# Gated linear recurrence block followed by a sliding-window attention block

A Trainium2 kernel in raw Bass, and a series of changes to it. Each change is traced through the code, then its result is given.

The kernel runs two layers over 2112 columns: projections with a short convolution and a gated recurrence, then projections with attention over a window of 128 keys. The projections go in 6 tiles of 352 columns, the recurrence in 8 tiles of 264, and attention in one sample tile of 2 units followed by 8 prompt tiles of 8 units each. Each large product takes, for each block of 128 rows, three matmuls over high and low parts of weights and inputs, accumulated in a PSUM bank. In attention the tensor engine makes scores, transposes and value products, the vector engine takes maxima, normalises and gates, the scalar engine copies `bank[4]` out of PSUM, and the GpSimd engine makes low parts. Every engine has its own program, with units lagged by one or two steps, and counting semaphores order the accesses of different engines to the shared buffers.

## The inputs

The reference program's inputs, by name, type and shape:

~~~text
x_prompt: float32 [1, 2048, 1024]
x_sample: float32 [1, 64, 1024]
state_conv: float32 [1, 1, 3, 1024]
state_rglru: float32 [1, 1, 1024]
cache_k_win: float32 [1, 128, 2, 64]
cache_v_win: float32 [1, 128, 2, 64]
norm_a: float32 [1, 1024]
w_in_a: float32 [1, 1024, 2048]
conv_w: float32 [1, 4, 1024]
conv_b: float32 [1, 1024]
w_gate_x: float32 [1, 4, 256, 256]
b_gate_x: float32 [1, 1024]
w_gate_a: float32 [1, 4, 256, 256]
b_gate_a: float32 [1, 1024]
lru_lambda: float32 [1, 1024]
w_out_a: float32 [1, 1024, 1024]
norm_kv: float32 [1024]
w_kv: float32 [1024, 256]
k_norm: float32 [64]
norm_b: float32 [1, 1024]
w_in_b: float32 [1, 1024, 2048]
q_norm: float32 [1, 64]
sinks: float32 [1, 16]
w_out_b: float32 [1, 1024, 1024]
~~~

## The kernel

This version passes the check below. Parts that the changes do not touch are left out, as marked.

~~~python
from contextlib import ExitStack
import concourse.bass as bass
from concourse import mybir
from concourse.alu_op_type import AluOpType as ALU
F32 = mybir.dt.float32
F32R = mybir.dt.float32r
ACT = mybir.ActivationFunctionType
AX = mybir.AxisListType
P = 128
D = 1024
NB = D // P
SAMPLE = 64
PROMPT = 2048
TOTAL = SAMPLE + PROMPT
WINDOW = 128
CHUNK = 64
HEAD = 64
CONV = 4
HALO = CONV - 1
EPS = 1e-6
PT = 352
PN = TOTAL // PT
RT = 264
RN = TOTAL // RT
AT = 256
AN = PROMPT // AT
NG = 4
SLOTS_A, SLOTS_B, SLOTS_C = 8, 6, 2
UNITS_IN_A, UNITS_GATE, UNITS_KV, UNITS_OUT_A = 16, 4, 2, 8
U_A1 = 0
U_GATE = U_A1 + UNITS_IN_A
U_KV = U_GATE + UNITS_GATE
U_OUT_A = U_KV + UNITS_KV
U_B1 = U_OUT_A + UNITS_OUT_A
U_OUT_B = U_B1 + 16
UNITS = U_OUT_B + 8
class Parts:
    pass
def need(eng, sem, value):
    if isinstance(value, int) and value <= 0:
        return
    eng.wait_ge(sem, value)
# ... lines 43 to 50 left out
def known(s, low, high):
    return low <= s <= high if isinstance(s, int) else True
def cols(start, n):
    return bass.ds(start, n)
def build(nc, A):
    stack = ExitStack()
    with stack:
        def sem(name):
            return stack.enter_context(nc.semaphore(name))
        def sems(name, n):
            return [sem(f"{name}{i}") for i in range(n)]
        def tensors(where):
            def sb(name, shape, dt=F32):
                return where.enter_context(nc.sbuf_tensor(name, shape, dt))
            return sb
# ... lines 66 to 85 left out
        banks = [stack.enter_context(nc.psum_tensor(f"bank{i}", [P, 512], F32)) for i in range(4, 8)]
        s_banks = stack.enter_context(nc.psum_tensor("s_banks", [P, 4, 512], F32))
        bank = [s_banks[:, i, :] for i in range(4)] + [b[:, :] for b in banks]
        N_CONST = 3
        G_A, G_KV, G_B, B_X, B_A, LAM, CB, H0, KN, QN = range(10)
        CW = 10
# ... lines 92 to 222 left out
        with ExitStack() as own:
# ... lines 224 to 236 left out
            m.rden = b("m_rden", [P, 2, 4])
            used = (4 * NB + 4) * (AT + SAMPLE) + 512 + 7 * 8
            b("m_gap", [P, 2 * SLOTS_B * D - used])
            m.q = [b(f"m_q{i}", [P, AT // CHUNK, NB, CHUNK]) for i in range(2)]
            m.k = [b(f"m_k{i}", [P, 2, WINDOW + AT]) for i in range(2)]
            m.vt = [b(f"m_vt{i}", [P, WINDOW + AT]) for i in range(2)]
            m.v = [b(f"m_v{i}", [P, 5, P]) for i in range(2)]
            m.p = b("m_p", [P, 2, 4, 192])
            m.sg = [b(f"m_sg{i}", [P, NB, AT]) for i in range(2)]
            m.pt_b = b("m_pt_b", [P, 512])
            m.y = b("m_y", [P, 2, 4, CHUNK])
        m.sg_loaded = sems("m_sg_loaded", 2)
        m.tile_loaded = sems("m_tile_loaded", 2)
        m.xres_loaded, m.stored = sems("m_xres_loaded", 2), sems("m_stored", 2)
        m.k_scaled = sem("m_k_scaled")
        m.s_done = sem("m_s_done")
        m.max_done = sem("m_max_done")
        m.nm_done = sem("m_nm_done")
# ... lines 255 to 268 left out
        m.va_done = sem("m_va_done")
        m.vb_done = sem("m_vb_done")
        m.out_done = sem("m_out_done")
        m.added = sem("m_added")
        m.p_zero = sem("m_p_zero")
        m.v_zero = sem("m_v_zero")
        three = ((0, 0), (0, 1), (1, 0))
        def nothing(s, j):
            pass
        def load_input(eng, m, s, blk):
            nx = m.x.shape[1]
            need(eng, m.x_lo, NB * s + blk + 1 - nx)
            need(eng, m.sq_done, NB * s + blk + 1 - nx)
            eng.dma_start(m.x[:, blk % nx, :], m.source.rearrange("(b p) t -> p b t", p=P)[:, blk, cols(s * PT, PT)])\
               .then_inc(m.x_loaded[blk % nx], 16)
        def high_input(eng, m, s, par, blk):
# ... lines 285 to 288 left out
            nc.scalar.activation(m.hi[par][:, blk, :], m.x[:, blk % nx, :], ACT.Copy,
                                 scale=vec[:, m.gain, blk:blk + 1]).then_inc(m.x_hi, 1)
            need(eng, m.sq_added, n)
            nc.scalar.activation(m.sq[:, 0, :], m.x[:, blk % nx, :], ACT.Square).then_inc(m.sq_done, 1)
        def low_input(eng, m, s, par, blk):
            nx, n = m.x.shape[1], NB * s + blk
            eng.wait_ge(m.x_hi, n + 1)
            nc.vector.scalar_tensor_tensor(out=m.lo[par][:, blk, :], in0=m.x[:, blk % nx, :],
                                           scalar=vec[:, m.gain, blk:blk + 1], in1=m.hi[par][:, blk, :].bitcast(F32),
                                           op0=ALU.mult, op1=ALU.subtract).then_inc(m.x_lo, 1)
            eng.wait_ge(m.sq_done, n + 1)
            if blk == 0:
                need(eng, m.ms_done, s)
                nc.vector.tensor_copy(m.acc[:, 0, :], m.sq[:, 0, :]).then_inc(m.sq_added, 1)
            else:
                eng.wait_ge(m.sq_added, n)
                nc.vector.tensor_tensor(m.acc[:, 0, :], m.acc[:, 0, :], m.sq[:, 0, :], ALU.add)\
                  .then_inc(m.sq_added, 1)
        def run_project(eng, m, body):
            if m.first_weights:
# ... lines 309 to 315 left out
            def body(s, par):
                for j in range(2 * NB):
                    if isinstance(s, int) and s == PN and j in starts:
                        starts[j]()
                    if known(s, 0, PN - 1) and j < NB:
                        load_input(eng, m, s, j)
                    if known(s, 1, PN):
                        t = s - 1
                        if j >= NB:
                            eng.wait_ge(m.silu_done, NB * t + j - NB + 1)
                        elif m.heads:
                            eng.wait_ge(m.q_normed, NB * t + j + 1)
                        else:
                            eng.wait_ge(m.conv_done, NB * t + j + 1)
                        dst = m.dst[j // NB].rearrange("(b p) t -> p b t", p=P)
                        eng.dma_start(dst[:, j % NB, cols(t * PT, PT)], m.out[:, place(j), :])\
                           .then_inc(m.stored[place(j)], 16)
# ... lines 333 to 335 left out
        def project_scalar(eng, m, after):
            def body(s, par):
                t = s - 1
                if known(s, 1, PN):
                    eng.wait_ge(m.ms_done, t + 1)
                    need(eng, m.evacuated, 2 * NB * t)
                    nc.scalar.activation(m.std[:, :], m.sum_bank[:, 0:PT], ACT.Sqrt, scale=1.0 / D,
                                         bias=eps[:, 0:1]).then_inc(m.std_done, 1)
                for j in range(2 * NB):
                    if known(s, 1, PN):
                        if m.heads and j < NB:
                            eng.wait_ge(m.evacuated, 2 * NB * t + j + 1)
                            need(eng, m.qms_done, NB * t + j - 1)
                            nc.scalar.activation(m.q2[:, j % 2, :], m.q[:, j % 4, :], ACT.Square)\
                              .then_inc(m.q2_done, 1)
                    blk = input_place(s, j)
                    if blk is not None:
                        if m.heads and blk == 0 and isinstance(s, int) and s == 1:
                            eng.wait_ge(recurrent_stored, 1)
                        high_input(eng, m, s, par, blk)
                    if known(s, 1, PN):
                        if m.heads and 2 <= j < NB + 2:
                            q = j - 2
                            eng.wait_ge(m.qms_done, NB * t + q + 1)
                            need(eng, m.q_normed, NB * t + q)
                            nc.scalar.activation(m.qstd[:, :], bank[5 + q % 2][:, 0:PT], ACT.Sqrt,
                                                 scale=1.0 / HEAD, bias=eps[:, 0:1]).then_inc(m.qstd_done, 1)
                        if j >= NB:
                            eng.wait_ge(m.evacuated, 2 * NB * t + j + 1)
                            nc.scalar.activation(m.out[:, place(j), :], m.out[:, place(j), :], ACT.Silu)\
                              .then_inc(m.silu_done, 1)
                    unit = project_unit(m, s, j)
                    if unit:
                        high_part(eng, *unit)
                    after(s, j)
            run_project(eng, m, body)
        LW_TERMS = 8
        LW_STEPS = 5 + 2 * LW_TERMS + 4
# ... lines 374 to 412 left out
            def body(s, par):
                t = s - 1
                if known(s, 1, PN):
                    eng.wait_ge(m.std_done, t + 1)
                    nc.vector.reciprocal(m.std[:, :], m.std[:, :]).then_inc(m.rstd_done, 1)
                for j in range(2 * NB):
                    if known(s, 1, PN):
                        eng.wait_ge(m.rstd_done, t + 1)
                        eng.wait_ge(m.proj_done, 2 * NB * t + j + 1)
                        if m.heads and NB <= j < NB + 3:
                            norm_head(t, j - 3)
                        if j >= NB:
                            need(eng, m.stored[place(j)], stored_before(t, j))
                            dst = m.out[:, place(j), :]
                        elif m.heads:
                            dst = m.q[:, j % 4, :]
                        else:
                            branch(s, t, j)
                            continue_input(s, par, j)
                            continue
                        if m.heads and j < NB:
                            need(eng, m.q_normed, NB * t + j - 3)
                        nc.vector.tensor_tensor(dst, m.banks[j % 4][:, 0:PT], m.std[:, :], ALU.mult)\
                          .then_inc(m.evacuated, 1)
                        if m.heads and 3 <= j < NB:
                            norm_head(t, j - 3)
                    continue_input(s, par, j)
# ... lines 440 to 480 left out
        def project_tensor(eng, m, after):
# ... lines 482 to 486 left out
            def body(s, par):
                if not known(s, 1, PN):
                    return
                t, tp = s - 1, 1 - par
                for j in range(2 * NB):
                    eng.wait_ge(w_split, m.unit + j + 1)
                    need(eng, m.evacuated, 2 * NB * t + j - 3)
                    w = slot_of(m.unit + j)
                    for n, (kt, (pw, px)) in enumerate((kt, q) for kt in range(NB) for q in three):
                        if j == 0 and n % 3 == 0:
                            eng.wait_ge(m.x_lo, NB * t + kt + 1)
                        x = (m.hi, m.lo)[px][tp]
                        mm = nc.tensor.matmul(m.banks[j % 4][:, 0:PT], w[pw][:, kt * P:(kt + 1) * P], x[:, kt, :],
                                              start=(n == 0), stop=(n == 3 * NB - 1))
                    mm.then_inc(m.proj_done, 1)
                    if j == 0:
                        eng.wait_ge(m.sq_added, NB * (t + 1))
                        need(eng, m.std_done, t)
                        nc.tensor.matmul(m.sum_bank[:, 0:PT], ones[:, :], m.acc[:, 0, :], start=True, stop=True)\
                          .then_inc(m.ms_done, 1)
                    after(s, j)
                    if m.heads and 2 <= j < NB + 2:
                        head_sum(t, j - 2)
            run_project(eng, m, body)
        VECTOR_UNITS = 4
# ... lines 512 to 514 left out
        SLOTS_IN_B = (list(range(UNITS_GATE)) + list(range(UNITS_GATE + UNITS_KV, SLOTS_A + SLOTS_B))
                      + list(range(UNITS_GATE, UNITS_GATE + UNITS_KV)) + [SLOTS_A + SLOTS_B, SLOTS_A + SLOTS_B + 1])
        SLOTS_OUT_B = [k for k in SLOTS_IN_B if k < SLOTS_A]
        def slot_of(u):
# ... lines 519 to 522 left out
            return slot(SLOTS_IN_B[u - U_B1], b1.extra) if u < U_OUT_B else slot(SLOTS_OUT_B[u - U_OUT_B])
        def high_part(eng, u, freed=None, count=0):
            eng.wait_ge(raw_loaded[u % 2], 16 * (u // 2 + 1))
            if freed is not None:
                eng.wait_ge(freed, count)
            nc.scalar.activation(slot_of(u)[0], raw[:, u % 2, :], ACT.Copy).then_inc(w_high, 1)
        def low_part(eng, ops, u):
            high, low = slot_of(u)
# ... lines 531 to 578 left out
        x_src = A["xT"].rearrange("(b p) t -> p b t", p=P)
        x1_dst = A["x1"].rearrange("(b p) t -> p b t", p=P)
        conv0 = A["conv0"].rearrange("(b p) t -> p b t", p=P)
        def back_pair(s, g):
            t, pair, lag = (s - 1, g - 2, 1) if g >= 2 else (s - 2, g + 2, 2)
            return (t, 2 * pair) if known(s, lag, RN - 1 + lag) else None
        EARLY = {(PN, 9): 0, (PN, 13): 1}
        def run_recurrent(eng, turn, last, after=None):
            def body(s, par):
                for g in range(NG):
                    if not (isinstance(s, int) and s == 0 and g < len(EARLY)):
                        turn(s, par, g)
                    if after:
                        after(s, g)
            run_steps(eng, 2, RN - 2, last, body)
        def ahead(s, par, g):
            if g < NG - 1:
                return (s, g + 1) if known(s, 0, RN - 1) else None
            return (s + 1, 0) if known(s, 0, RN - 2) else None
# ... lines 598 to 600 left out
        def lagged(s, par, g, d):
            if g >= d:
                return (s, par, g - d) if known(s, 0, RN - 1) else None
            return (s - 1, 1 - par, g - d + NG) if known(s, 1, RN) else None
        def recurrent_sync(eng):
# ... lines 606 to 614 left out
            def load_x(pair, q):
# ... lines 616 to 618 left out
                need(eng, r.x1_low, NB * t + blk - 1)
                eng.dma_start(r.x1[:, q, :], x_src[:, blk, cols(t * RT, RT)]).then_inc(r.x_loaded[q], 16)
            def store_x1(pair, q):
                t, blk = pair[0], pair[1] + q
                eng.wait_ge(r.resid_done, NB * t + blk + 1)
                eng.dma_start(x1_dst[:, blk, cols(t * RT, RT)], r.x1[:, q, :]).then_inc(r.x1_stored[q], 16)
            def body(s, par):
                for g in range(NG):
# ... lines 627 to 652 left out
                    if isinstance(s, int) and (s, g) == (RN, 2):
                        eng.wait_ge(r.y_low, NG * RN)
                        for stored in r.x1_stored:
                            eng.wait_ge(stored, 16 * NB)
# ... lines 657 to 676 left out
            for state, name in ((halo_sample, "conv_sample"), (halo, "conv_prompt")):
                eng.dma_start(A[name].rearrange("(b p) t -> p b t", p=P), state[:, :, :]).then_inc(misc_stored, 16)
            eng.wait_ge(r.h_kept, NG * RN)
            eng.dma_start(A["h_prompt"], h_last[:, :]).then_inc(misc_stored, 16)
            eng.dma_start(A["h_sample"], h_sample[:, :]).then_inc(misc_stored, 16)
# ... lines 682 to 687 left out
        def recurrent_vector(eng):
            def high(s, g):
                n, q = NG * s + g, g % 2
                eng.wait_ge(r.xc_loaded[g], 16 * (s + 1))
                need(eng, r.gates_done, 4 * (n - 1))
                nc.vector.tensor_copy(r.xc_hi[:, q, :, :], r.xc[:, g, :, :]).then_inc(r.xc_high, 1)
            def one_minus(s, par, g):
                n, q = NG * s + g, g % 2
                eng.wait_ge(r.a2_done, n + 1)
                nc.vector.scalar_tensor_tensor(out=r.th[:, q, :, :], in0=r.tr[:, q, :, :], scalar=1.0,
                                               in1=r.th[:, q, :, :], op0=ALU.add, op1=ALU.mult).then_inc(r.m2_done, 1)
            def gated_input(s, par, g):
                n, q = NG * s + g, g % 2
                eng.wait_ge(r.gates_read, 4 * n + 4)
                nc.vector.scalar_tensor_tensor(out=r.ti[:, q, :, :], in0=r.ti[:, q, :, :], scalar=1.0,
# ... lines 703 to 729 left out
            def residual(pair, q):
                t, blk = pair[0], pair[1] + q
                mth = NB * t + blk
                eng.wait_ge(r.out_done, mth + 1)
                eng.wait_ge(r.x_loaded[q], 16 * (NB // 2 * t + blk // 2 + 1))
                nc.vector.tensor_tensor(r.x1[:, q, :], bank[4 + q][:, 0:RT], r.x1[:, q, :], ALU.add)\
                  .then_inc(r.resid_done, 1)
                eng.wait_ge(r.resid_done, mth + 1)
                need(eng, r.kv_mm, mth - 1)
                nc.vector.tensor_scalar(r.x1_hi[:, q, :], r.x1[:, q, :], vec[:, G_KV, blk:blk + 1], None, ALU.mult)\
                  .then_inc(r.x1_high, 1)
                need(eng, r.sq_added, mth - 1)
                nc.vector.tensor_tensor(r.sq[:, q, :], r.x1[:, q, :], r.x1[:, q, :], ALU.mult).then_inc(r.sq_done, 1)
                eng.wait_ge(r.x1_high, mth + 1)
                nc.vector.scalar_tensor_tensor(out=r.x1_lo[:, q, :], in0=r.x1[:, q, :],
                                               scalar=vec[:, G_KV, blk:blk + 1], in1=r.x1_hi[:, q, :].bitcast(F32),
                                               op0=ALU.mult, op1=ALU.subtract).then_inc(r.x1_low, 1)
            def add_square(pair, q):
                t, blk = pair[0], pair[1] + q
                mth = NB * t + blk
                eng.wait_ge(r.sq_done, mth + 1)
                if blk == 0:
                    need(eng, r.ms_done, t)
                    nc.vector.tensor_copy(r.acc[:, :], r.sq[:, q, :]).then_inc(r.sq_added, 1)
                else:
                    eng.wait_ge(r.sq_added, mth)
                    nc.vector.tensor_tensor(r.acc[:, :], r.acc[:, :], r.sq[:, q, :], ALU.add).then_inc(r.sq_added, 1)
            def tail_read(t):
                eng.wait_ge(r.std_done, t + 1)
                need(eng, r.kv_read, 2 * t)
                nc.vector.reciprocal(r.rstd[:, :], r.std[:, :]).then_inc(r.rstd_done, 1)
                eng.wait_ge(r.rstd_done, t + 1)
                eng.wait_ge(r.kv_mm, NB * (t + 1))
                need(eng, r.k_stored, 16 * t)
                nc.vector.tensor_tensor(r.k[:, :], bank[6][:, 0:RT], r.rstd[:, :], ALU.mult).then_inc(r.kv_read, 1)
                need(eng, r.v_stored, 16 * t)
                nc.vector.tensor_tensor(r.v[:, :], bank[7][:, 0:RT], r.rstd[:, :], ALU.mult).then_inc(r.kv_read, 1)
                eng.wait_ge(r.kv_read, 2 * t + 1)
                need(eng, r.kms_done, t)
# ... lines 769 to 773 left out
                nc.vector.scalar_tensor_tensor(out=r.k[:, :], in0=r.k[:, :], scalar=vec[:, KN, 0:1], in1=r.std[:, :],
                                               op0=ALU.mult, op1=ALU.mult).then_inc(r.k_done, 1)
            def turn(s, par, g):
                one, two, pair = lagged(s, par, g, 1), lagged(s, par, g, 2), back_pair(s, g)
                if isinstance(s, int) and (s, g) == (0, 0):
                    high(0, 0)
                if ahead(s, par, g):
                    high(*ahead(s, par, g))
                if one:
                    one_minus(*one)
                if two:
                    scan(*two)
                if one:
                    gated_input(*one)
                if pair:
                    residual(pair, 0)
                if two:
                    y_high(*two)
                if known(s, 2, RN + 1) and g == 2:
                    tail_read(s - 2)
                if known(s, 2, RN + 1) and g == 3:
                    tail_norm(s - 2)
                if pair:
                    add_square(pair, 0)
                    residual(pair, 1)
                    add_square(pair, 1)
            def after_project(s, j):
                if isinstance(s, int) and (s, j) == (PN, NB):
                    decays(eng)
                if isinstance(s, int) and (s, j) in ((PN, 7), (PN, 12)):
                    turn(0, 0, 0 if j == 7 else 1)
            def after_slot(s, g):
# ... lines 806 to 810 left out
        def recurrent_scalar(eng):
            def multiplier(s, par, g):
                n, q = NG * s + g, g % 2
                eng.wait_ge(r.m2_done, n + 1)
                nc.scalar.activation(r.th[:, q, :, :], r.th[:, q, :, :], ACT.Sqrt, scale=0.25).then_inc(r.mult_done, 1)
            def gates(s, g):
                n, q = NG * s + g, g % 2
# ... lines 818 to 825 left out
                for blk in range(2):
                    c = 2 * g + blk
                    nc.scalar.activation(r.a[:, q, blk, :], r.tr[:, q, blk, :], ACT.Exp, scale=neg_decay[:, c:c + 1],
                                         bias=neg_decay[:, c:c + 1]).then_inc(r.decayed, 1)
                need(eng, r.y_low, n - 1)
                for blk in range(2):
                    c = 2 * g + blk
                    nc.scalar.activation(r.th[:, q, blk, :], r.tr[:, q, blk, :], ACT.Tanh, scale=decay[:, c:c + 1],
                                         bias=decay[:, c:c + 1]).then_inc(r.decayed, 1)
                eng.wait_ge(r.decayed, 4 * n + 4)
                nc.scalar.activation(r.tr[:, q, :, :], r.a[:, q, :, :], ACT.Square).then_inc(r.a2_done, 1)
            def turn(s, par, g):
                one, t = lagged(s, par, g, 1), s - 2
                if isinstance(s, int) and (s, g) == (0, 0):
                    eng.wait_ge(lw_step, LW_STEPS)
                if one:
                    multiplier(*one)
                if known(s, 2, RN + 1) and g == 2:
                    eng.wait_ge(r.ms_done, t + 1)
                    need(eng, r.k_done, t)
                    nc.scalar.activation(r.std[:, :], bank[5][:, 0:RT], ACT.Sqrt, scale=1.0 / D,
                                         bias=eps[:, 0:1]).then_inc(r.std_done, 1)
                if known(s, 2, RN + 1) and g == 3:
                    eng.wait_ge(r.rstd_done, t + 1)
                    eng.wait_ge(r.kms_done, t + 1)
                    nc.scalar.activation(r.std[:, :], bank[5][:, 0:RT], ACT.Sqrt, scale=1.0 / HEAD,
                                         bias=eps[:, 0:1]).then_inc(r.kstd_done, 1)
                if known(s, 0, RN - 1):
                    gates(s, g)
                for unit in recurrent_units(s, g):
                    high_part(eng, *unit)
            def after_project(s, j):
                if isinstance(s, int) and (s, j) in EARLY:
                    turn(0, 0, EARLY[s, j])
# ... lines 860 to 865 left out
            def low(s, g):
                n, q = NG * s + g, g % 2
                eng.wait_ge(r.xc_high, n + 1)
                need(eng, r.gates_done, 4 * (n - 1))
                nc.gpsimd.tensor_tensor(r.xc_lo[:, q, :, :], r.xc[:, g, :, :],
                                        r.xc_hi[:, q, :, :].bitcast(F32), ALU.subtract).then_inc(r.xc_low, 1)
            def output(s, par, g):
                n, q = NG * s + g, g % 2
                eng.wait_ge(r.h_kept, n + 1)
                eng.wait_ge(r.sg_loaded[q], 16 * (2 * s + g // 2 + 1))
                nc.gpsimd.tensor_tensor(r.th[:, q, :, :], r.th[:, q, :, :], r.sg[:, q, :, :], ALU.mult)\
                  .then_inc(r.y_done, 1)
                eng.wait_ge(r.y_high, n + 1)
                nc.gpsimd.tensor_tensor(r.y_lo[par][:, 2 * g:2 * g + 2, :], r.th[:, q, :, :],
                                        r.y_hi[par][:, 2 * g:2 * g + 2, :].bitcast(F32), ALU.subtract)\
                  .then_inc(r.y_low, 1)
# ... lines 882 to 906 left out
        def recurrent_tensor(eng):
            def gates(s, g):
# ... lines 909 to 912 left out
                for mat in range(2):
                    for ob in range(2):
                        need(eng, r.gates_read, 4 * (n - 1) + 2 * mat + ob + 1)
                        for i, (kt, (pw, px)) in enumerate((kt, c) for kt in range(2) for c in three):
                            at = (mat * 2 + kt) * 2 * P + ob * P
                            mm = nc.tensor.matmul(bank[2 * mat + ob][:, 0:RT], w[pw][:, at:at + P],
                                                  x[px][:, q, kt, :], start=(i == 0), stop=(i == 5))
                        mm.then_inc(r.gates_done, 1)
            def kv(t, blk):
                mth = NB * t + blk
                eng.wait_ge(r.x1_low, mth + 1)
                if blk == 0:
                    need(eng, r.kv_read, 2 * t)
                    eng.wait_ge(w_split, U_KV + 2)
                for o in range(2):
                    w = slot(UNITS_GATE + o)
                    for i, (pw, px) in enumerate(three):
                        mm = nc.tensor.matmul(bank[6 + o][:, 0:RT], w[pw][:, blk * P:(blk + 1) * P],
                                              (r.x1_hi, r.x1_lo)[px][:, blk % 2, :],
                                              start=(blk == 0 and i == 0), stop=(blk == NB - 1 and i == 2))
                mm.then_inc(r.kv_mm, 1)
            def out(t, tp, blk):
                mth = NB * t + blk
                if blk == 0:
                    eng.wait_ge(r.y_low, NG * (t + 1))
                if blk == 1:
                    need(eng, r.std_done, t)
# ... lines 940 to 995 left out
        LAST = AN + 1
        def unit_of(s, i):
            return i if isinstance(s, int) and s == 0 else 2 + 8 * (s - 1) + i
        def units(s):
            return 2 if isinstance(s, int) and s == 0 else 8
        def lagged_unit(s, par, i, d):
            if i >= d:
                return s, par, i - d
            if isinstance(s, int) and s == 0:
                return None
            return s - 1, 1 - par, units(s - 1) + i - d
# ... lines 1007 to 1012 left out
        def attention_sync(eng):
# ... lines 1014 to 1046 left out
            def start():
                eng.wait_ge(b1.proj_done, 2 * NB * (PN - 1))
                eng.wait_ge(b1.x_lo, NB * PN)
                eng.wait_ge(b1.sq_done, NB * PN)
                for stored in b1.stored:
                    eng.wait_ge(stored, 16 * NB // 2)
                tile(0, 0)
                tile(1, 1)
            def body(s, par):
                for i in range(units(s)):
                    ob = out_block(s, i)
                    if ob:
                        load_residual(*ob)
                    if 1 <= i <= 4 and known(s, 1, AN - 1):
                        tile(s + 1, 1 - par, (i - 1,))
                    if i == 5 and known(s, 1, AN - 1):
                        tile_gate(s + 1, 1 - par)
# ... lines 1064 to 1068 left out
            project_sync(eng, b1, {0: start})
            eng.wait_ge(b1.proj_done, 2 * NB * PN)
            tile_gate(0, 0)
            tile_gate(1, 1)
# ... lines 1073 to 1084 left out
        def run_attention(eng, body):
            for s in range(4):
                body(s, s % 2)
            with eng.Fori(0, (AN - 4) // 2) as i:
                body(i * 2 + 4, 0)
                body(i * 2 + 5, 1)
            body(AN, 0)
# ... lines 1092 to 1095 left out
        def attention_tensor(eng):
            def scores(s, par, i):
# ... lines 1098 to 1102 left out
                for e in range(2):
                    rows = slice(e * HEAD, (e + 1) * HEAD)
                    for bp in range(2):
                        blk = 4 * n + 2 * bp
                        mm = nc.tensor.matmul(s_banks[:, 2 * (i % 2) + e, bp * 192 + v0:(bp + 1) * 192],
                                              m.q[par][rows, j, blk:blk + 2, :].rearrange("p b t -> p (b t)"),
                                              m.k[par][rows, n, j * CHUNK + v0:j * CHUNK + 192],
                                              start=True, stop=True, skip_group_check=True)
                mm.then_inc(m.s_done, 1)
            def transpose_p(s, par, i):
                u = unit_of(s, i)
                eng.wait_ge(m.p_done, u + 1)
                need(eng, m.pta_done, u)
                need(eng, m.ptb_done, u)
                if i == 0:
                    eng.wait_ge(m.va_done, s + 1)
                    eng.wait_ge(m.vb_done, s + 1)
                for k in range(4):
                    nc.tensor.transpose(bank[4][:, k * P:(k + 1) * P], m.p[:, i % 2, k, 0:P], ident[:, :])
                for k in range(4):
                    mm = nc.tensor.transpose(bank[5][:, k * P:(k + 1) * P], m.p[:, i % 2, k, CHUNK:192], ident[:, :])
                mm.then_inc(m.t_done, 1)
            def transpose_v(s, par):
                before = unit_of(s, 0)
                need(eng, m.pta_done, before)
                need(eng, m.ptb_done, before)
                loaded(eng, s, par)
                if isinstance(s, int) and s == 1:
                    eng.wait_ge(m.v_zero, 1)
                pairs = 2 if isinstance(s, int) and s == 0 else 5
                for k in range(min(pairs, 4)):
                    nc.tensor.transpose(bank[4][:, k * P:(k + 1) * P], m.vt[par][:, k * CHUNK:k * CHUNK + P], ident[:, :])
                k = pairs - 1
                nc.tensor.transpose(bank[5][:, 0:P], m.vt[par][:, k * CHUNK:k * CHUNK + P], ident[:, :])\
                  .then_inc(m.vt_done, 1)
            def values(s, par, i):
                u, (j, n) = unit_of(s, i), divmod(i, 2)
                eng.wait_ge(m.pta_done, u + 1)
                eng.wait_ge(m.ptb_done, u + 1)
                eng.wait_ge(m.va_done, s + 1)
                eng.wait_ge(m.vb_done, s + 1)
                need(eng, m.y_done, u)
                for e in range(2):
                    out = bank[6][e * HEAD:(e + 1) * HEAD, 0:AT]
                    nc.tensor.matmul(out, m.v[par][:, j, n * HEAD:(n + 1) * HEAD], m.pt_a[:, e * AT:(e + 1) * AT],
                                     start=True, stop=False, skip_group_check=True)
                    mm = nc.tensor.matmul(out, m.v[par][HEAD:P, j + 1, n * HEAD:(n + 1) * HEAD],
                                          m.pt_b[HEAD:P, e * AT:(e + 1) * AT], start=False, stop=True,
                                          skip_group_check=True)
                mm.then_inc(m.pv_done, 1)
            def output(ts, tp, blk, width):
                nth = NB * (ts - 1) + blk
                last = isinstance(ts, int) and ts == AN
                eng.wait_ge(w_split, U_OUT_B + blk + 1)
                eng.wait_ge(m.y_low, 2 + 8 * ts)
                need(eng, m.added, nth - 1 if last and blk else nth)
                w = slot_of(U_OUT_B + blk)
                for n, (kt, (pw, px)) in enumerate((kt, c) for kt in range(NB) for c in three):
                    mm = nc.tensor.matmul(out_bank(ts, blk)[:, 0:width], w[pw][:, kt * P:(kt + 1) * P],
                                          (m.y_hi, m.y_lo)[px][tp][:, kt, 0:width], start=(n == 0),
                                          stop=(n == 3 * NB - 1))
                mm.then_inc(m.out_done, 1)
            def body(s, par):
                for i in range(units(s)):
                    one, two, ob = lagged_unit(s, par, i, 1), lagged_unit(s, par, i, 2), out_block(s, i)
                    scores(s, par, i)
                    if two:
                        values(*two)
                    if one:
                        transpose_p(*one)
                    if ob:
                        output(ob[0], par if i < 2 else 1 - par, ob[1], AT)
                    if i == 0:
                        transpose_v(s, par)
            eng.wait_ge(b1.evacuated, 2 * NB * PN)
            run_attention(eng, body)
            s, par = LAST, LAST % 2
# ... lines 1180 to 1186 left out
        def attention_vector(eng):
# ... lines 1188 to 1194 left out
            def maximum(s, par, i):
                u, q, n = unit_of(s, i), i % 2, i % 2
                v0 = valid(s, i)
                if v0 and i < 2:
                    eng.wait_ge(m.t_done, u - 1)
                    nc.vector.memset(m.p[:, q, :, 0:WINDOW], 0.0).then_inc(m.p_zero, 1)
                eng.wait_ge(m.s_done, u + 1)
                pair = s_banks[:, 2 * q:2 * q + 2, 0:384].rearrange("p e (b k) -> p e b k", b=2)
                nc.vector.tensor_reduce(m.nmax[:, q, :].rearrange("p (e b) -> p e b", e=2), pair[:, :, :, v0:192],
                                        AX.X, ALU.max, negate=True).then_inc(m.max_done, 1)
                eng.wait_ge(m.max_done, u + 1)
                need(eng, m.exp_done, 4 * (u - 1))
# ... lines 1207 to 1212 left out
            def normalise(s, par, i):
                u, q = unit_of(s, i), i % 2
                eng.wait_ge(m.exp_done, 4 * u + 4)
                eng.wait_ge(m.es_done, u + 1)
                nc.vector.tensor_tensor(m.dsum[:, q, :], m.den[:, q, :], m.es[:, q, :], ALU.add).then_inc(m.dsum_done, 1)
                eng.wait_ge(m.dsum_done, u + 1)
                nc.vector.reciprocal(m.rden[:, q, :], m.dsum[:, q, :]).then_inc(m.rden_done, 1)
                eng.wait_ge(m.rden_done, u + 1)
                for k in range(4):
                    op = nc.vector.tensor_scalar(m.p[:, q, k, :], m.p[:, q, k, :], m.rden[:, q, k:k + 1], None, ALU.mult)
                op.then_inc(m.p_done, 1)
            def read_pt_b(s, i):
                u = unit_of(s, i)
                eng.wait_ge(m.t_done, u + 1)
                need(eng, m.pv_done, u)
                nc.vector.tensor_copy(m.pt_b[HEAD:P, :], bank[5][HEAD:P, :]).then_inc(m.ptb_done, 1)
            def read_v(s, par):
                pairs = 2 if isinstance(s, int) and s == 0 else 5
                eng.wait_ge(m.vt_done, s + 1)
                nc.vector.tensor_copy(m.v[par][:, pairs - 1, :], bank[5][:, 0:P]).then_inc(m.vb_done, 1)
            def gate(s, par, i):
                u, (j, n), q = unit_of(s, i), divmod(i, 2), i % 2
                eng.wait_ge(m.pv_done, u + 1)
                need(eng, m.y_low, u - 1)
                eng.wait_ge(m.sg_loaded[par], s * 8 + (16 if par == 0 else 8))
                c0 = j * CHUNK
                nc.vector.tensor_tensor(m.y[:, q, :, :], bank[6][:, 0:AT].rearrange("p (b t) -> p b t", b=4),
                                        m.sg[par][:, 4 * n:4 * n + 4, c0:c0 + CHUNK], ALU.mult).then_inc(m.y_done, 1)
                eng.wait_ge(m.y_done, u + 1)
                dst = y_part(m.y_hi, s, par, i)
                nc.vector.tensor_copy(dst, m.y[:, q, :, :]).then_inc(m.y_high, 1)
# ... lines 1244 to 1251 left out
            def body(s, par):
                for i in range(units(s)):
                    one, two, ob = lagged_unit(s, par, i, 1), lagged_unit(s, par, i, 2), out_block(s, i)
                    maximum(s, par, i)
                    if two:
                        gate(*two)
                    if one:
                        read_pt_b(one[0], one[2])
                    normalise(s, par, i)
                    if ob:
                        add(ob[0], ob[1], AT)
                    if i == 0:
                        read_v(s, par)
                    if i == units(s) - 2 and known(s, 0, AN - 1):
                        scale_keys(s + 1, 1 - par)
            def after_project(s, j):
                if isinstance(s, int) and (s, j) == (PN, 12):
                    loaded(eng, 1, 1)
                    nc.vector.memset(m.vt[1][:, 0:WINDOW], 0.0).then_inc(m.v_zero, 1)
                    scale_keys(0, 0)
            project_vector(eng, b1, after_project)
# ... lines 1273 to 1282 left out
        def y_part(parts, s, par, i):
            j, n = divmod(i, 2)
            if isinstance(s, int) and s == 0:
                return parts[AN % 2][:, 4 * n:4 * n + 4, AT:AT + SAMPLE]
            return parts[par][:, 4 * n:4 * n + 4, j * CHUNK:(j + 1) * CHUNK]
# ... lines 1288 to 1291 left out
        def attention_scalar(eng):
# ... lines 1293 to 1315 left out
            def read_pt_a(s, i):
                u = unit_of(s, i)
                eng.wait_ge(m.t_done, u + 1)
                need(eng, m.pv_done, u)
                nc.scalar.activation(m.pt_a[:, :], bank[4][:, :], ACT.Copy).then_inc(m.pta_done, 1)
            def read_v(s, par):
                n = 1 if isinstance(s, int) and s == 0 else 4
                eng.wait_ge(m.vt_done, s + 1)
                nc.scalar.activation(m.v[par][:, 0:n, :], bank[4][:, 0:n * P].rearrange("p (a b) -> p a b", a=n),
                                     ACT.Copy).then_inc(m.va_done, 1)
            def body(s, par):
                for i in range(units(s)):
                    one = lagged_unit(s, par, i, 1)
                    exps(s, i)
                    if one:
                        read_pt_a(one[0], one[2])
                    ob = out_block(s, i)
                    if ob:
                        store(ob[0], ob[1], AT)
                    if i == 0:
                        read_v(s, par)
# ... lines 1337 to 1344 left out
        def attention_gpsimd(eng):
            def low(s, par, i):
                u, q = unit_of(s, i), i % 2
                eng.wait_ge(m.y_high, u + 1)
                nc.gpsimd.tensor_tensor(y_part(m.y_lo, s, par, i), m.y[:, q, :, :],
                                        y_part(m.y_hi, s, par, i).bitcast(F32), ALU.subtract).then_inc(m.y_low, 1)
            run_attention(eng, lambda s, par: [low(s, par, i) for i in range(units(s))])
        block = stack.enter_context(nc.Block())
        @block.sync
        def _(eng):
            nc.disable_value_cache = True
            eng.dma_start(vec[:, :, :], A["vec"]).then_inc(const_loaded, 16)
            eng.dma_start(sink[:, :], A["sinks"]).then_inc(const_loaded, 16)
            eng.dma_start(halo[:, :, :], conv0).then_inc(const_loaded, 16)
            recurrent_sync(eng)
            eng.dma_start(A["k_prompt"], A["k"][:, TOTAL - WINDOW:TOTAL]).then_inc(misc_stored, 16)
            eng.dma_start(A["v_prompt"], A["v"][:, TOTAL - WINDOW:TOTAL]).then_inc(misc_stored, 16)
            eng.dma_start(A["k_sample"][:, 0:WINDOW - SAMPLE], A["k0"][:, SAMPLE:WINDOW]).then_inc(misc_stored, 16)
            eng.dma_start(A["k_sample"][:, WINDOW - SAMPLE:WINDOW], A["k"][:, 0:SAMPLE]).then_inc(misc_stored, 16)
            eng.dma_start(A["v_sample"][:, 0:WINDOW - SAMPLE], A["v0"][:, SAMPLE:WINDOW]).then_inc(misc_stored, 16)
            eng.dma_start(A["v_sample"][:, WINDOW - SAMPLE:WINDOW], A["v"][:, 0:SAMPLE]).then_inc(misc_stored, 16)
            attention_sync(eng)
            nc.disable_value_cache = False
        @block.gpsimd
        def _(eng):
            load_unit(eng, 0)
            load_unit(eng, 1)
            nc.gpsimd.memset(ident[:, :], 0.0).then_inc(const_pool, 1)
            eng.wait_ge(const_pool, 1)
            nc.gpsimd.affine_select(out=ident[:, :], in_=ident[:, :], compare_op=ALU.not_equal, fill=1.0, base=0,
# ... lines 1375 to 1379 left out
        def _(eng):
            eng.wait_ge(const_loaded, 16 * N_CONST)
            nc.scalar.activation(lw[:, 0, :], vec[:, LAM, :], ACT.Abs).then_inc(lw_act, 1)
            eng.wait_ge(lw_act, 1)
            nc.scalar.activation(lw[:, 1, :], lw[:, 0, :], ACT.Exp, scale=-1.0).then_inc(lw_act, 1)
            eng.wait_ge(const_made, 3)
            recurrent_scalar(eng)
# ... lines 1387 to 1389 left out
        def _(eng):
# ... lines 1391 to 1397 left out
            eng.wait_ge(const_loaded, 16 * N_CONST)
            nc.vector.tensor_scalar(neg_sink[:, :], sink[:, :], -1.0, None, ALU.mult).then_inc(const_made, 1)
            nc.vector.tensor_scalar(kq_scale[:, :], vec[:, QN, 0:1], HEAD ** -0.5, None, ALU.mult)\
              .then_inc(const_made, 1)
# ... lines 1402 to 1411 left out
INPUTS = {"xT": (D, TOTAL), "conv0": (D, HALO), "k0": (P, WINDOW), "v0": (P, WINDOW),
          "weights": (UNITS, P, D), "vec": (P, 16, NB), "sinks": (P, 8)}
OUTPUTS = {"yT": (D, TOTAL), "conv_prompt": (D, HALO), "conv_sample": (D, HALO), "h_prompt": (P, NB),
           "h_sample": (P, NB), "k_prompt": (P, WINDOW), "v_prompt": (P, WINDOW), "k_sample": (P, WINDOW),
           "v_sample": (P, WINDOW)}
SCRATCH = {"xc": (D, TOTAL), "sga": (D, TOTAL), "x1": (D, TOTAL), "qn": (D, TOTAL), "sgb": (D, TOTAL),
           "k": (P, TOTAL), "v": (P, TOTAL)}
def layout(inputs):
# ... lines 1420 to 1430 left out
    def heads(v):
        return np.tile(np.tile(v, 2)[:, None], (1, NB))
# ... lines 1433 to 1446 left out
def program(nc):
    aps = {}
    for kind, group in (("ExternalInput", INPUTS), ("ExternalOutput", OUTPUTS), ("Internal", SCRATCH)):
        for name, shape in group.items():
            aps[name] = nc.dram_tensor(f"{name}_dram", shape, F32, kind=kind).ap()
# ... lines 1452 to 1472 left out
~~~

## The check

Each version is built for the chip and then run in the instruction-level simulator with its race detector on. The run must end, and the outputs must be finite and agree with the reference within bounds. A version can fail by a data race (a PSUM bank conflict among them), a semaphore race, a deadlock, NaN or inf, wrong values, a read of memory that it has not written, or a refusal by the build. The simulator fills memory that was never written with NaN and refuses most reads of bytes that still belong to an earlier tile.

## Change 1, to the kernel above

This one passes the check and is taken as given; some later changes start from it.

~~~diff
--- before.py
+++ after.py
@@ -240,11 +240,12 @@
             m.q = [b(f"m_q{i}", [P, AT // CHUNK, NB, CHUNK]) for i in range(2)]
             m.k = [b(f"m_k{i}", [P, 2, WINDOW + AT]) for i in range(2)]
             m.vt = [b(f"m_vt{i}", [P, WINDOW + AT]) for i in range(2)]
-            m.v = [b(f"m_v{i}", [P, 5, P]) for i in range(2)]
+            m.v = [b(f"m_v{i}", [P, 4, P]) for i in range(2)]
             m.p = b("m_p", [P, 2, 4, 192])
             m.sg = [b(f"m_sg{i}", [P, NB, AT]) for i in range(2)]
             m.pt_b = b("m_pt_b", [P, 512])
             m.y = b("m_y", [P, 2, 4, CHUNK])
+            m.v_low = [b(f"m_v_low{i}", [P, 4, P]) for i in range(2)]
         m.sg_loaded = sems("m_sg_loaded", 2)
         m.tile_loaded = sems("m_tile_loaded", 2)
         m.xres_loaded, m.stored = sems("m_xres_loaded", 2), sems("m_stored", 2)
@@ -272,6 +273,7 @@
         m.added = sem("m_added")
         m.p_zero = sem("m_p_zero")
         m.v_zero = sem("m_v_zero")
+        m.v_low_zero = sem("m_v_low_zero")
         three = ((0, 0), (0, 1), (1, 0))
         def nothing(s, j):
             pass
@@ -1141,13 +1143,16 @@
                 eng.wait_ge(m.ptb_done, u + 1)
                 eng.wait_ge(m.va_done, s + 1)
                 eng.wait_ge(m.vb_done, s + 1)
+                if isinstance(s, int) and s == 0 and i == 0:
+                    eng.wait_ge(m.v_low_zero, 2)
                 need(eng, m.y_done, u)
                 for e in range(2):
-                    out = bank[6][e * HEAD:(e + 1) * HEAD, 0:AT]
-                    nc.tensor.matmul(out, m.v[par][:, j, n * HEAD:(n + 1) * HEAD], m.pt_a[:, e * AT:(e + 1) * AT],
-                                     start=True, stop=False, skip_group_check=True)
-                    mm = nc.tensor.matmul(out, m.v[par][HEAD:P, j + 1, n * HEAD:(n + 1) * HEAD],
-                                          m.pt_b[HEAD:P, e * AT:(e + 1) * AT], start=False, stop=True,
+                    nc.tensor.matmul(bank[6][e * HEAD:(e + 1) * HEAD, 0:AT], m.v[par][:, j, n * HEAD:(n + 1) * HEAD],
+                                     m.pt_a[:, e * AT:(e + 1) * AT], start=True, stop=False, skip_group_check=True)
+                for e in range(2):
+                    mm = nc.tensor.matmul(bank[6][e * HEAD:(e + 1) * HEAD, 0:AT],
+                                          m.v_low[par][:, j, n * HEAD:(n + 1) * HEAD],
+                                          m.pt_b[:, e * AT:(e + 1) * AT], start=False, stop=True,
                                           skip_group_check=True)
                 mm.then_inc(m.pv_done, 1)
             def output(ts, tp, blk, width):
@@ -1225,11 +1230,11 @@
                 u = unit_of(s, i)
                 eng.wait_ge(m.t_done, u + 1)
                 need(eng, m.pv_done, u)
-                nc.vector.tensor_copy(m.pt_b[HEAD:P, :], bank[5][HEAD:P, :]).then_inc(m.ptb_done, 1)
+                nc.vector.tensor_copy(m.pt_b[:, :], bank[5][:, :]).then_inc(m.ptb_done, 1)
             def read_v(s, par):
                 pairs = 2 if isinstance(s, int) and s == 0 else 5
                 eng.wait_ge(m.vt_done, s + 1)
-                nc.vector.tensor_copy(m.v[par][:, pairs - 1, :], bank[5][:, 0:P]).then_inc(m.vb_done, 1)
+                nc.vector.tensor_copy(m.v_low[par][HEAD:P, pairs - 2, :], bank[5][HEAD:P, 0:P]).then_inc(m.vb_done, 1)
             def gate(s, par, i):
                 u, (j, n), q = unit_of(s, i), divmod(i, 2), i % 2
                 eng.wait_ge(m.pv_done, u + 1)
@@ -1321,8 +1326,11 @@
             def read_v(s, par):
                 n = 1 if isinstance(s, int) and s == 0 else 4
                 eng.wait_ge(m.vt_done, s + 1)
-                nc.scalar.activation(m.v[par][:, 0:n, :], bank[4][:, 0:n * P].rearrange("p (a b) -> p a b", a=n),
-                                     ACT.Copy).then_inc(m.va_done, 1)
+                pairs = bank[4][:, 0:n * P].rearrange("p (a b) -> p a b", a=n)
+                copied = nc.scalar.activation(m.v[par][:, 0:n, :], pairs, ACT.Copy)
+                if n > 1:
+                    copied = nc.scalar.activation(m.v_low[par][HEAD:P, 0:n - 1, :], pairs[HEAD:P, 1:n, :], ACT.Copy)
+                copied.then_inc(m.va_done, 1)
             def body(s, par):
                 for i in range(units(s)):
                     one = lagged_unit(s, par, i, 1)
@@ -1348,6 +1356,9 @@
                 eng.wait_ge(m.y_high, u + 1)
                 nc.gpsimd.tensor_tensor(y_part(m.y_lo, s, par, i), m.y[:, q, :, :],
                                         y_part(m.y_hi, s, par, i).bitcast(F32), ALU.subtract).then_inc(m.y_low, 1)
+            eng.wait_ge(b1.evacuated, 2 * NB * PN)
+            for i in range(2):
+                nc.gpsimd.memset(m.v_low[i][0:HEAD, :, :], 0.0).then_inc(m.v_low_zero, 1)
             run_attention(eng, lambda s, par: [low(s, par, i) for i in range(units(s))])
         block = stack.enter_context(nc.Block())
         @block.sync
~~~

## Change 2, on top of change 1

~~~diff
--- before.py
+++ after.py
@@ -1326,11 +1326,8 @@
             def read_v(s, par):
                 n = 1 if isinstance(s, int) and s == 0 else 4
                 eng.wait_ge(m.vt_done, s + 1)
-                pairs = bank[4][:, 0:n * P].rearrange("p (a b) -> p a b", a=n)
-                copied = nc.scalar.activation(m.v[par][:, 0:n, :], pairs, ACT.Copy)
-                if n > 1:
-                    copied = nc.scalar.activation(m.v_low[par][HEAD:P, 0:n - 1, :], pairs[HEAD:P, 1:n, :], ACT.Copy)
-                copied.then_inc(m.va_done, 1)
+                nc.scalar.activation(m.v[par][:, 0:n, :], bank[4][:, 0:n * P].rearrange("p (a b) -> p a b", a=n),
+                                     ACT.Copy).then_inc(m.va_done, 1)
             def body(s, par):
                 for i in range(units(s)):
                     one = lagged_unit(s, par, i, 1)
~~~

The change removes the scalar engine's copy of `bank[4]` into `m.v_low` and raises `m.va_done` from the copy into `m.v`. Two things are to be checked: whether every `m.v_low[par][HEAD:P, j, :]` that `values` multiplies is written for its tile, and whether `m.va_done` and `m.vb_done` together cover all that `values` reads from `m.v` and `m.v_low`.

In the version it starts from, `m.v_low` has three writers. The GpSimd engine zeroes rows `0:HEAD`, the vector engine's `read_v` writes rows `HEAD:P` at index `pairs - 2`, and the scalar engine's second copy wrote rows `HEAD:P` at `0:n - 1`, which is `0:3` for `n = 4`. That copy is gone. Tile 0 stays whole: `pairs` is 2, so index 0 is written, and its 2 units use only `j = 0`. Tile 1 has `pairs` 5, so only index 3 is written, while its 8 units run over `j` 0 to 3.

`m.va_done` now counts the copy into `m.v[par][:, 0:n, :]`, which covers all four `j`. `m.vb_done` counts the copy into index 3 alone. `values(1, 1, 0)` therefore passes both waits at count 2 and multiplies `m.v_low[par][:, j, n * HEAD:(n + 1) * HEAD]` with `par = 1` and `j = 0` over 128 rows. Rows 64 to 127 of that slice have no writer, so the matmul reads bytes that `m.v_low[1]` never received. On a chip, stale data would enter the sum.

Verdict: it reads memory that it has not written, or goes out of bounds.

Result: the version read memory that it had not written, or went out of bounds.

~~~text
RuntimeError: Attempt to read data for sbuf tensor m_v_low1 (id: 104) accessed memory that's potentially conflicting with
  - b1_hi1 (line 64, 
~~~

## Change 3, on top of change 1

~~~diff
--- before.py
+++ after.py
@@ -243,9 +243,10 @@
             m.v = [b(f"m_v{i}", [P, 4, P]) for i in range(2)]
             m.p = b("m_p", [P, 2, 4, 192])
             m.sg = [b(f"m_sg{i}", [P, NB, AT]) for i in range(2)]
-            m.pt_b = b("m_pt_b", [P, 512])
+            m.pt_b = b("m_pt_b", [P, 256])
             m.y = b("m_y", [P, 2, 4, CHUNK])
-            m.v_low = [b(f"m_v_low{i}", [P, 4, P]) for i in range(2)]
+            m.v_last = [b(f"m_v_last{i}", [P, 2, 4, P]) for i in range(2)]
+            m.p_last = b("m_p_last", [P, 2, 4, CHUNK])
         m.sg_loaded = sems("m_sg_loaded", 2)
         m.tile_loaded = sems("m_tile_loaded", 2)
         m.xres_loaded, m.stored = sems("m_xres_loaded", 2), sems("m_stored", 2)
@@ -273,7 +274,7 @@
         m.added = sem("m_added")
         m.p_zero = sem("m_p_zero")
         m.v_zero = sem("m_v_zero")
-        m.v_low_zero = sem("m_v_low_zero")
+        m.v_last_zero = sem("m_v_last_zero")
         three = ((0, 0), (0, 1), (1, 0))
         def nothing(s, j):
             pass
@@ -1135,7 +1136,8 @@
                 for k in range(min(pairs, 4)):
                     nc.tensor.transpose(bank[4][:, k * P:(k + 1) * P], m.vt[par][:, k * CHUNK:k * CHUNK + P], ident[:, :])
                 k = pairs - 1
-                nc.tensor.transpose(bank[5][:, 0:P], m.vt[par][:, k * CHUNK:k * CHUNK + P], ident[:, :])\
+                nc.tensor.transpose(bank[5][:, 0:P], m.vt[par][:, k * CHUNK:k * CHUNK + P], ident[:, :])
+                nc.tensor.transpose(bank[5][0:HEAD, P:2 * P], m.vt[par][:, pairs * CHUNK:(pairs + 1) * CHUNK], ident[:, :])\
                   .then_inc(m.vt_done, 1)
             def values(s, par, i):
                 u, (j, n) = unit_of(s, i), divmod(i, 2)
@@ -1143,17 +1145,16 @@
                 eng.wait_ge(m.ptb_done, u + 1)
                 eng.wait_ge(m.va_done, s + 1)
                 eng.wait_ge(m.vb_done, s + 1)
-                if isinstance(s, int) and s == 0 and i == 0:
-                    eng.wait_ge(m.v_low_zero, 2)
                 need(eng, m.y_done, u)
                 for e in range(2):
                     nc.tensor.matmul(bank[6][e * HEAD:(e + 1) * HEAD, 0:AT], m.v[par][:, j, n * HEAD:(n + 1) * HEAD],
                                      m.pt_a[:, e * AT:(e + 1) * AT], start=True, stop=False, skip_group_check=True)
-                for e in range(2):
-                    mm = nc.tensor.matmul(bank[6][e * HEAD:(e + 1) * HEAD, 0:AT],
-                                          m.v_low[par][:, j, n * HEAD:(n + 1) * HEAD],
-                                          m.pt_b[:, e * AT:(e + 1) * AT], start=False, stop=True,
-                                          skip_group_check=True)
+                for bp in range(2):
+                    for e in range(2):
+                        mm = nc.tensor.matmul(bank[6][e * HEAD:(e + 1) * HEAD, bp * P:(bp + 1) * P],
+                                              m.v_last[par][:, bp, j, n * HEAD:(n + 1) * HEAD],
+                                              m.pt_b[:, e * P:(e + 1) * P], start=False, stop=True,
+                                              skip_group_check=True)
                 mm.then_inc(m.pv_done, 1)
             def output(ts, tp, blk, width):
                 nth = NB * (ts - 1) + blk
@@ -1223,18 +1224,28 @@
                 eng.wait_ge(m.dsum_done, u + 1)
                 nc.vector.reciprocal(m.rden[:, q, :], m.dsum[:, q, :]).then_inc(m.rden_done, 1)
                 eng.wait_ge(m.rden_done, u + 1)
-                for k in range(4):
-                    op = nc.vector.tensor_scalar(m.p[:, q, k, :], m.p[:, q, k, :], m.rden[:, q, k:k + 1], None, ALU.mult)
-                op.then_inc(m.p_done, 1)
+                rden = m.rden[:, q, :].unsqueeze(2)
+                nc.vector.tensor_tensor(m.p_last[:, q, :, :], m.p[:, q, :, WINDOW:192], rden.broadcast_to([P, 4, CHUNK]),
+                                        ALU.mult)
+                nc.vector.tensor_tensor(m.p[:, q, :, 0:WINDOW], m.p[:, q, :, 0:WINDOW],
+                                        rden.broadcast_to([P, 4, WINDOW]), ALU.mult).then_inc(m.p_done, 1)
             def read_pt_b(s, i):
                 u = unit_of(s, i)
                 eng.wait_ge(m.t_done, u + 1)
                 need(eng, m.pv_done, u)
-                nc.vector.tensor_copy(m.pt_b[:, :], bank[5][:, :]).then_inc(m.ptb_done, 1)
+                nc.vector.tensor_copy(m.pt_b[:, :], bank[5][:, 0:2 * P]).then_inc(m.ptb_done, 1)
             def read_v(s, par):
                 pairs = 2 if isinstance(s, int) and s == 0 else 5
                 eng.wait_ge(m.vt_done, s + 1)
-                nc.vector.tensor_copy(m.v_low[par][HEAD:P, pairs - 2, :], bank[5][HEAD:P, 0:P]).then_inc(m.vb_done, 1)
+                if isinstance(s, int) and s < 2:
+                    eng.wait_ge(m.v_last_zero, s + 1)
+                nc.vector.tensor_copy(m.v_last[par][HEAD:P, 1, pairs - 2, :], bank[5][HEAD:P, 0:P])
+                if pairs == 2:
+                    copied = nc.vector.tensor_copy(m.v_last[par][0:HEAD, 0, 0, :], bank[5][0:HEAD, P:2 * P])
+                else:
+                    copied = nc.vector.tensor_copy(m.v_last[par][0:HEAD, 0, 2:4, :],
+                                                   bank[5][0:HEAD, 0:2 * P].rearrange("p (a b) -> p a b", a=2))
+                copied.then_inc(m.vb_done, 1)
             def gate(s, par, i):
                 u, (j, n), q = unit_of(s, i), divmod(i, 2), i % 2
                 eng.wait_ge(m.pv_done, u + 1)
@@ -1329,7 +1340,10 @@
                 pairs = bank[4][:, 0:n * P].rearrange("p (a b) -> p a b", a=n)
                 copied = nc.scalar.activation(m.v[par][:, 0:n, :], pairs, ACT.Copy)
                 if n > 1:
-                    copied = nc.scalar.activation(m.v_low[par][HEAD:P, 0:n - 1, :], pairs[HEAD:P, 1:n, :], ACT.Copy)
+                    if isinstance(s, int) and s < 2:
+                        eng.wait_ge(m.v_last_zero, s + 1)
+                    nc.scalar.activation(m.v_last[par][HEAD:P, 1, 0:3, :], pairs[HEAD:P, 1:4, :], ACT.Copy)
+                    copied = nc.scalar.activation(m.v_last[par][0:HEAD, 0, 0:2, :], pairs[0:HEAD, 2:4, :], ACT.Copy)
                 copied.then_inc(m.va_done, 1)
             def body(s, par):
                 for i in range(units(s)):
@@ -1358,7 +1372,7 @@
                                         y_part(m.y_hi, s, par, i).bitcast(F32), ALU.subtract).then_inc(m.y_low, 1)
             eng.wait_ge(b1.evacuated, 2 * NB * PN)
             for i in range(2):
-                nc.gpsimd.memset(m.v_low[i][0:HEAD, :, :], 0.0).then_inc(m.v_low_zero, 1)
+                nc.gpsimd.memset(m.v_last[i][:, :, :, :], 0.0).then_inc(m.v_last_zero, 1)
             run_attention(eng, lambda s, par: [low(s, par, i) for i in range(units(s))])
         block = stack.enter_context(nc.Block())
         @block.sync
~~~

The change replaces `m.v_low` with a two-part `m.v_last`, halves `m.pt_b`, and has `normalise` write the last `CHUNK` columns of `m.p` to `m.p_last`. Two things are to be checked: whether the memsets of `m.v_last` precede every copy into it, and whether `transpose_p` leaves in `bank[5][:, 0:2 * P]` the normalised weights in the order that `values` pairs with `m.v_last`.

The two memsets of `m.v_last[i][:, :, :, :]` each raise `m.v_last_zero`. The Trainium skill, "GPSIMD Engine Reference", says each core takes instructions in turn and completion needs all eight, so count 1 means buffer 0 and count 2 both. The vector `read_v` waits for `s + 1` at tiles 0 and 1. The scalar one waits at tile 1; at tile 0 its `n` is 1 and it leaves `m.v_last` alone. The memsets come first.

`normalise` scales `m.p[:, q, :, 0:WINDOW]` in place and puts the scaled last 64 columns into `m.p_last`. `transpose_p` still reads `m.p[:, i % 2, k, CHUNK:192]`. So `bank[5][:, 0:P]` holds, for `k = 0`, keys 64 to 127 in rows `0:HEAD` and unscaled keys 128 to 191 in rows `HEAD:P`; `bank[5][:, P:2 * P]` holds the same for `k = 1`.

With `k = 2e + b`, both belong to `e = 0`. `values` uses the second as `e = 1`, and at `bp = 0` multiplies last-chunk values by weights of keys 64 to 127. Everything is written and ordered, but the attention sums are wrong.

Verdict: it gives wrong values.

Result: the version gave wrong values.

~~~text
output 0 (1, 2048, 1024): relative error 8.558e-01 (under 2e-2 is asked for); farthest at (0, 20, 503): -48.43275833129883 for 45.81066131591797
output 1 (1, 64, 1024): relative error 1.267e+00 (under 2e-2 is asked for); farthest at (0, 63, 229): -39.390987396240234 for 57.402462005615234
output 2 (1, 1, 3, 1024): relative error 2.314e-06 (under 2e-2 is asked for); farthest at (0, 0, 0, 132): -3.793931245803833 for -3.793943166732788
output 3 (1, 1, 1024): relative error 5.616e-06 (under 2e-2 is asked for); farthest at (0, 0, 1011): 1.833402156829834 for 1.8334200382232666
output 4 (1, 128, 2, 64): relative error 1.813e-06 (under 2e-2 is asked for); farthest at (0, 123, 1, 36): 0.3869466483592987 for 0.3869166970252991
[cut]
~~~

## Change 4, to the kernel above

~~~diff
--- before.py
+++ after.py
@@ -1225,7 +1225,7 @@
                 u = unit_of(s, i)
                 eng.wait_ge(m.t_done, u + 1)
                 need(eng, m.pv_done, u)
-                nc.vector.tensor_copy(m.pt_b[HEAD:P, :], bank[5][HEAD:P, :]).then_inc(m.ptb_done, 1)
+                nc.vector.tensor_copy(m.pt_b[:, :], bank[5][:, :]).then_inc(m.ptb_done, 1)
             def read_v(s, par):
                 pairs = 2 if isinstance(s, int) and s == 0 else 5
                 eng.wait_ge(m.vt_done, s + 1)
~~~

The change makes `read_pt_b` copy all 128 partitions of `bank[5]` into `m.pt_b`, where it copied only partitions `HEAD:P`. Two things are to be checked: whether `transpose_p` has written every partition and column of `bank[5]` by the `m.t_done` count awaited, and whether partitions `0:HEAD` of the memory under `m.pt_b` have no other user when the copy writes them.

`transpose_p` writes `bank[5][:, k * P:(k + 1) * P]` for `k` 0 to 3, each from the 128 columns `m.p[:, i % 2, k, CHUNK:192]`. Each fills 128 partitions, and the four fill 512 columns, the size of `m.pt_b`. The last raises `m.t_done`, and the Trainium skill, "TensorE: Matmul & The Clock Gate", has matmuls complete in program order, so count `u + 1` covers all four. Before `bank[5]` is written again, `transpose_p` waits for `m.ptb_done` at `u` and `transpose_v` at `before`, so the wider read ends first.

`m.pt_b` is one `[P, 512]` tensor, with the same byte range on every partition. `values` takes only `m.pt_b[HEAD:P, e * AT:(e + 1) * AT]`, and the copy waits for `m.pv_done` at `u`, so earlier products are finished.

The first `m.t_done` follows the tensor engine's wait for `b1.evacuated` at 96, all 16 products of 6 tiles. The printed projection instructions address their buffers as `[:, ...]`, on all partitions. The bytes are therefore free on `0:HEAD` when they are free on `HEAD:P`, which the passing kernel already writes under these same waits.

Verdict: it passes the check.

Result: the version passed the check.
